# A change to a kernel

A Trainium2 kernel in Tile. Each change is traced through the code before it is run; then its result is given, and at the end why.

## The inputs

From the reference program:

~~~python
D_MODEL = 1024
BATCH = 1
SEQ = 256
DEPTH = 2
CHUNK = 64
N_MIXERS = 2
N_GLA_LAYERS = (DEPTH + 1) // 2
N_LRU_LAYERS = DEPTH // 2
EPS = 1e-6
GLA_HEADS = 4
GLA_DK = D_MODEL // 2 // GLA_HEADS
GLA_DV = D_MODEL // GLA_HEADS
GLA_QK = GLA_HEADS * GLA_DK
GLA_VD = GLA_HEADS * GLA_DV
GLA_GATE_RANK = 16
GLA_GATE_TAU = 16.0
GLA_IN = 2 * GLA_QK + 2 * GLA_VD + GLA_GATE_RANK
LRU_WIDTH = D_MODEL
LRU_BLOCKS = 4
LRU_BLOCK_W = LRU_WIDTH // LRU_BLOCKS
CONV_W = 4
LRU_C = 8.0
N_EXPERTS = 16
N_GROUPS = 4
EXPERTS_PER_GROUP = N_EXPERTS // N_GROUPS
TOP_K = 2
D_EXPERT = 512
kernel_name = "hybrid_gla_rglru_grouped_moe_adaln"
_drawn_inputs = setup_inputs
def setup_inputs(seed: int = 0) -> dict:
    key = jax.random.key(seed)
    ks = iter(jax.random.split(key, 40))
    f32 = jnp.float32
    def nrm(shape, scale):
        return jax.random.normal(next(ks), shape, f32) * scale
    def gain(shape):
        return 1.0 + nrm(shape, 0.05)
    D = D_MODEL
    p = {}
    p["x"] = nrm((BATCH, SEQ, D), 1.0)
    p["c"] = nrm((BATCH, D), 1.0)
    p["gla_w_in"] = nrm((N_GLA_LAYERS, D, GLA_IN), D ** -0.5)
    p["gla_w_gate_up"] = nrm((N_GLA_LAYERS, GLA_GATE_RANK, GLA_QK), GLA_GATE_RANK ** -0.5)
    p["gla_b_gate"] = nrm((N_GLA_LAYERS, GLA_QK), 0.1)
    p["gla_norm_g"] = gain((N_GLA_LAYERS, GLA_DV))
    p["gla_w_out"] = nrm((N_GLA_LAYERS, GLA_VD, D), GLA_VD ** -0.5)
    p["lru_w_in"] = nrm((N_LRU_LAYERS, D, 2 * LRU_WIDTH), D ** -0.5)
    p["lru_conv_w"] = nrm((N_LRU_LAYERS, CONV_W, LRU_WIDTH), CONV_W ** -0.5)
    p["lru_conv_b"] = nrm((N_LRU_LAYERS, LRU_WIDTH), 0.02)
    p["lru_w_r"] = nrm((N_LRU_LAYERS, LRU_BLOCKS, LRU_BLOCK_W, LRU_BLOCK_W), LRU_BLOCK_W ** -0.5)
    p["lru_b_r"] = nrm((N_LRU_LAYERS, LRU_BLOCKS, LRU_BLOCK_W), 0.02)
    p["lru_w_i"] = nrm((N_LRU_LAYERS, LRU_BLOCKS, LRU_BLOCK_W, LRU_BLOCK_W), LRU_BLOCK_W ** -0.5)
    p["lru_b_i"] = nrm((N_LRU_LAYERS, LRU_BLOCKS, LRU_BLOCK_W), 0.02)
    u = jax.random.uniform(next(ks), (N_LRU_LAYERS, LRU_WIDTH), f32, 0.9, 0.999)
    a_base = u ** (1.0 / LRU_C)
    p["lru_lambda"] = jnp.log(a_base) - jnp.log1p(-a_base)
    p["lru_w_out"] = nrm((N_LRU_LAYERS, LRU_WIDTH, D), LRU_WIDTH ** -0.5)
    p["router_w"] = nrm((D, N_EXPERTS), D ** -0.5)
    p["router_bias"] = nrm((N_EXPERTS,), 0.01)
    p["moe_w_gate"] = nrm((DEPTH, N_EXPERTS, D, D_EXPERT), D ** -0.5)
    p["moe_w_up"] = nrm((DEPTH, N_EXPERTS, D, D_EXPERT), D ** -0.5)
    p["moe_w_down"] = nrm((DEPTH, N_EXPERTS, D_EXPERT, D), D_EXPERT ** -0.5)
    p["norm_mix_g"] = gain((DEPTH, D))
    p["norm_ffn_g"] = gain((DEPTH, D))
    p["ada_w"] = nrm((DEPTH, D, 6 * D), 0.5 * D ** -0.5)
    p["ada_b"] = nrm((DEPTH, 6 * D), 0.02)
    p["final_norm_g"] = gain((D,))
    return p
def setup_inputs(seed=0):
    import zlib
    import numpy as np
    out = dict(_drawn_inputs(seed))
    spreads = {}
    factors = {'lru_conv_b': 2.69, 'lru_b_r': 64.0, 'lru_b_i': 8.0}
    for name, (base, spread) in spreads.items():
        noise = np.random.default_rng([zlib.crc32(name.encode()), seed]).standard_normal(out[name].shape)
        drawn = base * np.exp(spread * noise) if base else spread * noise
        out[name] = __import__('jax').numpy.asarray(drawn.astype(out[name].dtype))
    for name, factor in factors.items():
        out[name] = (out[name] * factor).astype(out[name].dtype)
    return out
~~~

## The kernel

This version passes the check below. Parts that the changes do not touch are left out, as marked.

~~~python
from contextlib import ExitStack
import concourse.bass as bass
import concourse.tile as tile
from concourse import mybir
from concourse.bass import ds
F32 = mybir.dt.float32
I32 = mybir.dt.int32
AF = mybir.ActivationFunctionType
OP = mybir.AluOpType
AX = mybir.AxisListType
PSUM = bass.MemoryType.PSUM
P = 128
D = 1024
S = 256
NM = S // P
DE = 512
NE = 16
NG = 4
EPS = 1e-6
BIG = 1e30
FAR = 4096.0
UNITS = [
# ... lines 23 to 31 left out
NS = 4
ND = NE - NS
SLOTS = 17
FILL = 400
class Stream:
    def __init__(self, pool, look):
        self.pool, self.look = pool, look
        self.fns, self.names, self.tiles = [], [], []
        self.at = 0
        self.also = {}
    def add(self, name, *fns):
        self.fns.extend(fns)
        self.names.extend([name] * len(fns))
    def ahead(self, n):
        while len(self.tiles) < min(n, len(self.fns)):
            if len(self.tiles) in self.also:
                self.also.pop(len(self.tiles))()
            t = self.pool.tile([P, 2048], F32, name="w")
            self.fns[len(self.tiles)](t)
            self.tiles.append(t)
    def get(self, name):
        assert self.names[self.at] == name, (self.names[self.at], name)
        self.ahead(self.at + self.look)
        t = self.tiles[self.at]
        self.tiles[self.at] = None
        self.at += 1
        return t
def trunk(ctx, tc, I, out):
    nc = tc.nc
    V, A, G, T = nc.vector, nc.scalar, nc.gpsimd, nc.tensor
    cst = ctx.enter_context(tc.tile_pool(name="cst", bufs=1))
    ring = ctx.enter_context(tc.tile_pool(name="ring", bufs=SLOTS))
    wk = ctx.enter_context(tc.tile_pool(name="wk", bufs=1))
    sm = ctx.enter_context(tc.tile_pool(name="sm", bufs=2))
    pp = ctx.enter_context(tc.tile_pool(name="pp", bufs=8, space=PSUM))
    stream = Stream(ring, SLOTS - 4)
    def bank():
        return pp.tile([P, 512], F32, name="ps")
    def big(name):
        return ring.tile([P, 2048], F32, name="w")
    def mid(name):
        return wk.tile([P, 1024], F32, name="mid", tag="mid", bufs=3)
    def s2(name):
        return sm.tile([P, 512], F32, name="s2", tag="s2", bufs=5)
    x = cst.tile([P, NM, D], F32, name="x")
    cond = cst.tile([P, 8], F32, name="cond")
# ... lines 78 to 80 left out
    tab = cst.tile([P, 512], F32, name="tab")
    V.memset(tab, 0.0)
    B_GATE, ADA_B, NORM, FINAL, GLA_G = 16, 17, 41, 49, 51
# ... lines 84 to 91 left out
    ident = cst.tile([P, P], F32, name="ident")
    one = cst.tile([P, 1], F32, name="one")
    ones = one.to_broadcast([P, P])
    after = cst.tile([P, P], F32, name="after")
    strict = cst.tile([P, P], F32, name="strict")
    chunk = cst.tile([P, 2], F32, name="chunk")
    iot = cst.tile([P, P], F32, name="iot")
    pid = cst.tile([P, 1], F32, name="pid")
# ... lines 100 to 102 left out
    V.tensor_scalar(ident, iot, pid, None, op0=OP.is_equal)
    V.tensor_scalar(strict, iot, pid, None, op0=OP.is_gt)
# ... lines 105 to 107 left out
    V.tensor_scalar(after, iot, pid, None, op0=OP.is_lt)
    V.memset(after[64:128, 0:64], 0.0)
    quad = cst.tile([P, 1], F32, name="quad")
# ... lines 111 to 113 left out
    half = cst.tile([P, 16], F32, name="half")
    V.memset(half, -0.5)
    utab = cst.tile([P, 8], F32, name="utab")
    G.iota(utab, pattern=[[P, 8]], base=0, channel_multiplier=0, allow_small_or_imprecise_dtypes=True)
    putab = cst.tile([P, 8], F32, name="putab")
    V.tensor_scalar(putab, utab, pid, None, op0=OP.add)
    desc = cst.tile([P, 16], F32, name="desc")
    V.tensor_scalar(desc, iot[:, 0:16], -1.0, 16.0, op0=OP.mult, op1=OP.add)
    rtab = cst.tile([P, 3, ND], F32, name="rtab")
    bc = cst.tile([P, 2, NE], F32, name="bc")
    be, ce = bc[:, 0], bc[:, 1]
    bc0 = cst.tile([P, 2, NE], F32, name="bc0")
    V.memset(bc0, 0.0)
    for u, unit in enumerate(UNITS):
        at = 0
        for kind, i, n in unit:
            b, c = (be[:, i:i + 1], ce[:, i:i + 1]) if kind == "s" else (rtab[:, 0, i:i + 1], rtab[:, 1, i:i + 1])
            G.memset(b, float(u * P + at * 32))
            G.memset(c, float(n * 32))
            if kind == "s":
                G.memset(bc0[:, 0, i:i + 1], float(u * P + at * 32))
                G.memset(bc0[:, 1, i:i + 1], float(n * 32))
            at += n
    G.iota(rtab[:, 2, :], pattern=[[1, ND]], base=NS, channel_multiplier=0, allow_small_or_imprecise_dtypes=True)
    rw = cst.tile([P, 8, NE], F32, name="rw")
    G.dma_start(rw.rearrange("p (h j) e -> p h (j e)", j=4), I["router_w"].rearrange("(h p j) e -> p h (j e)", p=P, j=4))
    rows = cst.tile([1, NE], F32, name="rows")
# ... lines 141 to 152 left out
    rb = cst.tile([P, NE], F32, name="rb")
    ps = bank()
    T.matmul(ps[:, 0:NE], ones[0:1, :], rows, start=True, stop=True)
    V.tensor_copy(rb, ps[:, 0:NE])
    def ada_piece(l, col, hh):
        def f(t):
            nc.sync.dma_start(t.rearrange("p (j n) -> p j n", j=4),
                              I["ada_w"][l].rearrange("(p j) n -> p j n", j=8)[:, 4 * hh:4 * hh + 4, col:col + 512])
        return f
    def ada_pieces(l, which, hf):
        return [ada_piece(l, which * D + 512 * hf, hh) for hh in range(2)]
    def k_piece(src, hh, col):
        def f(t):
            nc.sync.dma_start(t.rearrange("p (j n) -> p j n", j=4),
                              src[hh * 512:(hh + 1) * 512, col:col + 512].rearrange("(p j) n -> p j n", j=4))
        return f
    def row_piece(src, s):
        def f(t):
            nc.sync.dma_start(t.rearrange("p (j n) -> p j n", j=2),
                              src[s * 256:(s + 1) * 256, :].rearrange("(j p) n -> p j n", j=2))
        return f
    def gate_piece(src):
        def f(t):
            nc.sync.dma_start(t.rearrange("p (b n) -> p b n", b=8), src.rearrange("b (t p) n -> p (b t) n", p=P))
        return f
    order = [None, None]
    regs = {}
    def moe_piece(l, name, kind, i, s):
        src = I[name][l]
        n, j = (512, 4) if name != "moe_w_down" else (256, 2)
        def f(t):
            if kind == "s":
                a = src[i, s * n:(s + 1) * n, :].rearrange("(p j) n -> p (j n)", j=j)
            else:
                if (l, 0) not in regs:
                    for r in range(ND):
                        regs[l, r] = nc.sync.value_load(order[l][0:1, r:r + 1], min_val=NS, max_val=NE - 1)
                a = src[ds(regs[l, i], 1), s * n:(s + 1) * n, :].rearrange("o (p j) n -> (o p) (j n)", j=j)
            nc.sync.dma_start(t, a)
        return f
    def moe_pieces(l, unit):
        return [moe_piece(l, name, kind, i, s) for name in ("moe_w_gate", "moe_w_up", "moe_w_down")
                for s in range(2) for kind, i, n in unit]
# ... lines 196 to 216 left out
    def bcast_row(r, n=512):
        ps = bank()
        T.matmul(ps[:, 0:n], ident[:, r:r + 1].to_broadcast([P, P]), tab[:, 0:n], start=True, stop=True)
        d = s2("gain")
        A.copy(d[:, 0:n], ps[:, 0:n])
        return d[:, 0:n]
    tabT = cst.tile([P, 4, 64], F32, name="tabT")
    for j in range(4):
        ps = bank()
        T.transpose(ps[:, 0:P], tab.rearrange("r (p j) -> r j p", j=4)[:, j, :], ident)
        V.tensor_copy(tabT[:, j], ps[:, 0:64])
    ngT = cst.tile([P, 2], F32, name="ngT")
    ps = bank()
# ... lines 230 to 232 left out
    jobs, owed, mark = [], [], {}
    def fill(n=1):
        for _ in range(min(n, len(jobs))):
            l, which, hf, dst, gain = jobs.pop(0)
            r = ADA_B + l * 12 + which * 2 + hf
            wide = dst.shape[1] == D
            acc = dst[:, hf * 512:(hf + 1) * 512] if wide else sm.tile([P, 512], F32, name="acc", bufs=2)
            ws = [stream.get("a").rearrange("p (j n) -> p j n", j=4) for _ in range(2)]
            with tc.high_priority(offset=-FILL):
                for k in range(8):
                    w = ws[k // 4][:, k % 4]
                    if k:
                        V.scalar_tensor_tensor(acc, w, cond[:, k:k + 1], acc, op0=OP.mult, op1=OP.add)
                    else:
                        V.tensor_scalar(acc, w, cond[:, k:k + 1], None, op0=OP.mult)
                if wide:
                    V.scalar_tensor_tensor(acc, tab, ident[:, r:r + 1], acc, op0=OP.mult, op1=OP.add)
            if wide:
                owed.append((acc, None, None, None, ones))
            else:
                owed.append((acc, dst[:, 4 * hf:4 * hf + 4], r, gain + hf if gain is not None else None, ones))
    def fill_now():
        l, which, hf, dst, gain = jobs.pop(0)
        r = ADA_B + l * 12 + which * 2 + hf
        acc = sm.tile([P, 512], F32, name="acc", bufs=2)
        ps = bank()
        for hh in range(2):
            w = stream.get("a").rearrange("p (j n) -> p j n", j=4)
            for j in range(4):
                k = 4 * hh + j
                T.matmul(ps[32 * j:32 * j + 32], cond[:, k:k + 1].to_broadcast([P, 32]), w[:, j],
                         start=hh == 0, stop=hh == 1)
        A.copy(acc, ps)
        owed.append((acc, dst[:, 4 * hf:4 * hf + 4], r, gain + hf if gain is not None else None, quad))
    def settle(n=99):
        for _ in range(min(n, len(owed))):
            acc, dst, r, gain, sel = owed.pop(0)
            ps = bank()
            if dst is None:
                T.matmul(ps, sel, acc, start=True, stop=True)
                A.copy(acc, ps)
                continue
            av = acc.rearrange("q (p j) -> q j p", j=4)
            for j in range(4):
                T.matmul(ps[:, j:j + 1], av[:, j, :], sel[:, 0:1], start=True, stop=True)
            if gain is None:
                V.tensor_tensor(dst, ps[:, 0:4], tabT[:, :, r], op=OP.add)
            else:
                V.scalar_tensor_tensor(dst, ps[:, 0:4], 1.0, tabT[:, :, r], op0=OP.add, op1=OP.add)
                V.tensor_mul(dst, dst, tabT[:, :, gain])
    def scale_shift(l, i, by_half=False):
        g = cst.tile([P, 8], F32, name=f"gs{l}{i}")
        s = cst.tile([P, 8], F32, name=f"sh{l}{i}")
        both = [[(l, 3 * i + 1, hf, g, NORM + 4 * i + 2 * l) for hf in range(2)],
                [(l, 3 * i, hf, s, None) for hf in range(2)]]
        jobs.extend([both[v][hf] for hf in range(2) for v in range(2)] if by_half else both[0] + both[1])
        return g, s
    def gate_vec(l, i):
        g = wk.tile([P, D], F32, name="gate", bufs=2)
        jobs.extend((l, 3 * i + 2, hf, g, None) for hf in range(2))
        return g
    def stats(m):
        ss = sm.tile([P, 2], F32, name="ss")
        junk = s2("junk")
        for hf in range(2):
            A.activation(junk, x[:, m, hf * 512:(hf + 1) * 512], AF.Square, scale=1.0 / 32.0,
                         accum_out=ss[:, hf:hf + 1])
        r = sm.tile([P, 1], F32, name="rstd")
        V.scalar_tensor_tensor(r, ss[:, 0:1], EPS, ss[:, 1:2], op0=OP.add, op1=OP.add)
        G.tensor_tensor(r, r, half[:, 0:1], op=OP.pow)
        return r
    def new_h():
        return wk.tile([P, NM, D], F32, name="h"), wk.tile([P, 8, S], F32, name="hT")
    def scaled(h, m):
        r = stats(m)
        V.tensor_scalar(h[:, m, 0:512], x[:, m, 0:512], r, None, op0=OP.mult)
        A.activation(h[:, m, 512:D], x[:, m, 512:D], AF.Copy, scale=r)
    def bent(dst, src, k, gs):
        g, s = gs
        if k in (1, 3, 6):
            A.activation(dst, src, AF.Identity, scale=g[:, k:k + 1], bias=s[:, k:k + 1])
        else:
            b = V.tensor_scalar(dst, src, g[:, k:k + 1], s[:, k:k + 1], op0=OP.mult, op1=OP.add)
            mark["bent"] = b.ins
    def turn_h(h, hT, m, gs=None):
        hv = h[:, m, :].rearrange("t (b p j) -> t b j p", b=2, j=4)
        for b in range(2):
            ps = bank()
            for j in range(4):
                T.transpose(ps[:, j * P:(j + 1) * P], hv[:, b, j, :], ident)
            if gs is None:
                (A.copy if b == 0 else V.tensor_copy)(
                    hT[:, 4 * b:4 * b + 4, m * P:(m + 1) * P], ps.rearrange("p (j t) -> p j t", j=4))
            else:
                for j in range(4):
                    bent(hT[:, 4 * b + j, m * P:(m + 1) * P], ps[:, j * P:(j + 1) * P], 4 * b + j, gs)
    def norm(gs=None):
        h, hT = new_h()
        for m in range(NM):
            scaled(h, m)
            turn_h(h, hT, m, gs)
        return h, hT
    def out_route(yT, gate, gs, rest=None):
        w = [stream.get("o").rearrange("p (j n) -> p j n", j=2) for _ in range(4)]
        stream.look = SLOTS - 2
        h, hT = new_h()
        R = route_begin()
        def part(m, hf, between=None):
            sl = slice(hf * 512, (hf + 1) * 512)
            ps = bank()
            for k in range(8):
                if k == 4 and between:
                    between()
                T.matmul(ps, yT[:, k, m * P:(m + 1) * P], w[k // 2][:, k % 2, sl], start=k == 0, stop=k == 7)
            tmp = s2("tmp")
            V.tensor_mul(tmp, ps, gate[:, sl])
            V.tensor_add(x[:, m, sl], x[:, m, sl], tmp)
        late = len(jobs) > 2
        with tc.manual_schedule(engines={T.engine}):
            part(0, 0)
            part(0, 1)
            scaled(h, 0)
            if rest:
                rest()
            settle()
            part(1, 0)
            router(R, gs)
            turn_h(h, hT, 0)
            fill(2)
            part(1, 1, lambda: logits(R, hT, 0))
            stream.ahead(stream.at + SLOTS - 1)
            choose(R, 0)
            settle()
            scaled(h, 1)
            turn_h(h, hT, 1)
            xg, y, su = gather_begin(R)
            logits(R, hT, 1)
            gather(h, 0, one_hot(su, 0, "oh0")[0], R["gps"])
            choose(R, 1)
            route_count(R, 1)
            if late:
                fill_now()
            gather_end(R, h, xg, gs)
            if late:
                fill_now()
        R.update(xg=xg, y=y)
        return h, hT, R
    def tok_proj(hT, m, w):
        ps = bank()
        for k in range(8):
            T.matmul(ps, hT[:, k, m * P:(m + 1) * P], w[k // 4][:, k % 4, :], start=k == 0, stop=k == 7)
        return ps
    def get2():
        return [stream.get("i").rearrange("p (j n) -> p j n", j=4) for _ in range(2)]
    def gla(gs):
        h, hT = norm()
        v = big("v").rearrange("p (m n) -> p m n", m=2)
        la = mid("la").rearrange("p (m n) -> p m n", m=2)
        ed = mid("ed").rearrange("p (m n) -> p m n", m=2)
        def bend(b):
            fill_now()
            fill_now()
            settle()
            for k in range(4 * b, 4 * b + 4):
                bent(hT[:, k], hT[:, k], k, gs)
        pst = [[None] * NM for _ in range(3)]
        def half_proj(i, b):
            w = stream.get("i").rearrange("p (j n) -> p j n", j=4)
            for m in range(NM):
                if b == 0:
                    pst[i][m] = bank()
                for j in range(4):
                    T.matmul(pst[i][m], hT[:, 4 * b + j, m * P:(m + 1) * P], w[:, j], start=b == 0 and j == 0,
                             stop=b == 1 and j == 3)
# ... lines 407 to 410 left out
        ps = bank()
# ... lines 412 to 438 left out
        gam = sm.tile([P, 16], F32, name="gam", bufs=1)
# ... lines 440 to 471 left out
        def g_part(hf, m, w):
            ps = tok_proj(hT, m, w)
            d = sg[:, m, hf * 512:(hf + 1) * 512]
            A.activation(d, ps, AF.Silu)
        def o_part(m):
            pso = [bank(), bank()]
            ss = sm.tile([P, 4], F32, name="ss4")
# ... lines 479 to 489 left out
        def gated(m, hf, o, ss):
            for hd in (2 * hf, 2 * hf + 1):
                d = sg[:, m, hd * 256:(hd + 1) * 256]
                V.scalar_tensor_tensor(d, o[hd], ss[:, hd:hd + 1], d, op0=OP.mult, op1=OP.mult)
        oT = []
        def turn(m, hf):
            ps = bank()
            for j in range(4):
                k = 4 * hf + j
                T.transpose(ps[:, j * P:(j + 1) * P], sg[:, m, k * P:(k + 1) * P], ident)
            for b in range(2):
                dst = oT[0][:, 4 * hf + b:4 * hf + 4:2, m * P:(m + 1) * P]
                src = ps.rearrange("p (h b t) -> p b h t", h=2, b=2)[:, b]
                if b == 0:
                    A.activation(dst, src, AF.Copy, scale=ngT[:, b:b + 1])
                else:
                    V.tensor_scalar(dst, src, ngT[:, b:b + 1], None, op0=OP.mult)
# ... lines 507 to 526 left out
    def lru_consts():
        cv = cst.tile([P, 64], F32, name="cv")
        ps = bank()
# ... lines 530 to 532 left out
        e = sm.tile([P, 8], F32, name="lc_e", bufs=1)
        s = sm.tile([P, 8], F32, name="lc_s", bufs=1)
        q = sm.tile([P, 8], F32, name="lc_q", bufs=1)
        t = sm.tile([P, 8], F32, name="lc_t", bufs=1)
        A.activation(e, lam, AF.Abs)
        A.activation(e, e, AF.Exp, scale=-1.0)
        V.tensor_scalar(s, e, 2.0, None, op0=OP.add)
# ... lines 540 to 549 left out
        sp = cst.tile([P, 2, 8], F32, name="sp")
# ... lines 551 to 553 left out
    def lru(h, hT, cv, sp):
        xp = big("xp").rearrange("p (c t) -> p c t", c=8)
        xc = big("xc").rearrange("p (c t) -> p c t", c=8)
        def chan(w, ct):
            ps = bank()
            for k in range(8):
                T.matmul(ps[:, 0:S], w[k // 4][:, k % 4, ct * P:(ct + 1) * P], hT[:, k, :], start=k == 0, stop=k == 7)
            return ps[:, 0:S]
        for cc in range(2):
            w = get2()
            for ct in range(4):
                c = 4 * cc + ct
                A.copy(xp[:, c], chan(w, ct))
                V.tensor_scalar(xc[:, c], xp[:, c], cv[:, 24 + c:25 + c], cv[:, 32 + c:33 + c], op0=OP.mult, op1=OP.add)
                for j in range(1, 4):
                    V.scalar_tensor_tensor(xc[:, c, j:], xp[:, c, 0:S - j], cv[:, 24 - 8 * j + c:25 - 8 * j + c],
                                           xc[:, c, j:], op0=OP.mult, op1=OP.add)
        with tc.issue_after(mark["bent"]):
            fill()
        r = big("r").rearrange("p (c t) -> p c t", c=8)
        ig = xp
        th = big("th").rearrange("p (c t) -> p c t", c=8)
        def gates(dst, off):
            wg = stream.get("r").rearrange("p (b n) -> p b n", b=8)
            for b in range(4):
                for jt in range(2):
                    c = 2 * b + jt
                    ps = bank()
                    for it in range(2):
                        T.matmul(ps[:, 0:S], wg[:, 2 * b + it, jt * P:(jt + 1) * P], xc[:, 2 * b + it, :],
                                 start=it == 0, stop=it == 1)
                    A.activation(dst[:, c], ps[:, 0:S], AF.Sigmoid, bias=cv[:, off + c:off + c + 1])
# ... lines 586 to 600 left out
        gb = big("gb").rearrange("p (c t) -> p c t", c=8)
        for cc in range(2):
            w = get2()
            for ct in range(4):
                c = 4 * cc + ct
                A.activation(gb[:, c], chan(w, ct), AF.Gelu_apprx_tanh)
                V.tensor_mul(gb[:, c], xc[:, c], gb[:, c])
            fill((2, 3)[cc])
        settle(4)
        return gb
    def rt(name, *shape):
        return sm.tile([P, *shape], F32, name="r_" + name, bufs=1)
    def route_begin():
        A.activation(rt("pre", 1), half[:, 0:1], AF.Sigmoid)
        return dict(sc=rt("sc", NM, NE), oh=rt("oh", NM, 2, NE), ohs=rt("ohs", NM, NE), wv=rt("wv", NM, 2), ps=bank())
    def router(R, gs):
        g, s = gs
        w, b = rt("rw", 8, NE), sm.tile([1, NE], F32, name="r_rb", bufs=1)
        V.tensor_tensor(w, rw, g[:, :, None].to_broadcast([P, 8, NE]), op=OP.mult)
        for k in range(8):
            T.matmul(R["ps"][0:1, 3 * NE:4 * NE], s[:, k:k + 1], rw[:, k, :], start=k == 0, stop=k == 7)
        V.tensor_copy(b, R["ps"][0:1, 3 * NE:4 * NE])
        R.update(rw=w, rb=b)
    def logits(R, hT, m):
        ps = bank()
        T.matmul(ps[:, 0:NE], ones[0:1, :], R["rb"], start=True, stop=False)
        for k in range(8):
            T.matmul(ps[:, 0:NE], hT[:, k, m * P:(m + 1) * P], R["rw"][:, k, :], start=False, stop=k == 7)
        A.activation(R["sc"][:, m], ps[:, 0:NE], AF.Sigmoid)
    def choose(R, m):
        sc, oh, ohs = R["sc"][:, m], R["oh"][:, m], R["ohs"][:, m]
        sel, pr, gs, goh = rt("sel", NE), rt("pr", NG, 6), rt("gs", NG), rt("goh", NG)
        V.tensor_add(sel, sc, rb)
        s4 = sel.rearrange("p (g k) -> p g k", k=4)
        V.tensor_add(pr[:, :, 0:3], s4[:, :, 0:3], s4[:, :, 1:4])
        V.tensor_add(pr[:, :, 3:5], s4[:, :, 0:2], s4[:, :, 2:4])
        V.tensor_add(pr[:, :, 5:6], s4[:, :, 0:1], s4[:, :, 3:4])
        V.tensor_reduce(gs, pr, axis=AX.X, op=OP.max)
        def first_max(src, n, dst):
            mx = rt("mx", 1)
            V.tensor_reduce(mx, src, axis=AX.X, op=OP.max)
            V.scalar_tensor_tensor(dst, src, mx, desc[:, 16 - n:16], op0=OP.is_equal, op1=OP.mult)
            V.tensor_reduce(mx, dst, axis=AX.X, op=OP.max)
            V.tensor_scalar(dst, dst, mx, None, op0=OP.is_equal)
        first_max(gs, NG, goh)
        V.tensor_scalar(goh, goh, BIG, -BIG, op0=OP.mult, op1=OP.add)
        V.tensor_tensor(s4, s4, goh[:, :, None].to_broadcast([P, NG, 4]), op=OP.add)
        first_max(sel, NE, oh[:, 0])
        V.scalar_tensor_tensor(sel, oh[:, 0], -4.0 * BIG, sel, op0=OP.mult, op1=OP.add)
        first_max(sel, NE, oh[:, 1])
        V.tensor_add(ohs, oh[:, 0], oh[:, 1])
    def route_count(R, m):
        ps = R["ps"]
        if m == 0:
            T.matmul(ps[:, 0:NE], strict, R["ohs"][:, 0], start=True, stop=True)
        else:
            T.matmul(ps[:, NE:2 * NE], ones, R["ohs"][:, 0], start=True, stop=False)
            T.matmul(ps[:, NE:2 * NE], strict, R["ohs"][:, 1], start=False, stop=True)
            T.matmul(ps[:, 2 * NE:3 * NE], ones, R["ohs"][:, 0], start=True, stop=False)
            T.matmul(ps[:, 2 * NE:3 * NE], ones, R["ohs"][:, 1], start=False, stop=True)
    def slots(R, tab, name, ms):
        n = len(ms)
        m0 = ms[0]
        pos = R["ps"][:, m0 * NE:(m0 + n) * NE].rearrange("p (m e) -> p m e", m=n)
        ov, sl = rt("ov" + name, n, NE), rt(f"sl{n}", n, NE)
        pw, sv, su = rt(f"pw{n}", n, 2, NE), rt("sv" + name, n * 2), rt("su" + name, n * 2, 8)
        V.tensor_tensor(ov, pos, tab[:, 1, None, :].to_broadcast([P, n, NE]), op=OP.is_ge)
        V.tensor_tensor(sl, pos, tab[:, 0, None, :].to_broadcast([P, n, NE]), op=OP.add)
        V.scalar_tensor_tensor(sl, ov, FAR, sl, op0=OP.mult, op1=OP.add)
        V.tensor_tensor(pw, R["oh"][:, m0:m0 + n], sl[:, :, None, :].to_broadcast([P, n, 2, NE]), op=OP.mult)
        V.tensor_reduce(sv, pw.rearrange("p m c e -> p (m c) e"), axis=AX.X, op=OP.add)
        V.tensor_tensor(su, sv[:, :, None].to_broadcast([P, 2 * n, 8]), utab[:, None, :].to_broadcast([P, 2 * n, 8]),
                        op=OP.subtract)
        return ov, sv, su
    def one_hot(su, u, name):
        oh = sm.tile([P, P], F32, name=name)
        V.tensor_scalar(oh, iot, su[:, 0, u:u + 1], None, op0=OP.is_equal)
        return oh, V.scalar_tensor_tensor(oh, iot, su[:, 1, u:u + 1], oh, op0=OP.is_equal, op1=OP.add)
    def gather(h, m, oh, ps):
        hv = h[:, m, :].rearrange("t (b p j) -> t b j p", b=2, j=4)
        for k in range(8):
            b, j = k // 4, k % 4
            T.matmul(ps[b][:, j * P:(j + 1) * P], hv[:, b, j, :], oh, start=m == 0 and j == 0, stop=m == 1 and j == 3,
                     skip_group_check=True)
    def gather_begin(R):
        xy = big("xy")
        R["gps"] = [bank(), bank()]
        route_count(R, 0)
        return xy[:, 0:D].rearrange("p (j t) -> p j t", j=8), xy[:, D:2 * D], slots(R, bc0, "0", [0])[2]
    def gather_copy(ps, xg, gs):
        for k in range(8):
            bent(xg[:, k], ps[k // 4][:, (k % 4) * P:(k % 4 + 1) * P], k, gs)
    def gather_end(R, h, xg, gs):
        oh, R["first"] = one_hot(slots(R, bc0, "1", [1])[2], 0, "oh1")
        gather(h, 1, oh, R["gps"])
        gather_copy(R["gps"], xg, gs)
    def route_order(l, R):
        cnt = rt("cnt", NE)
        V.tensor_copy(cnt, R["ps"][:, 2 * NE:3 * NE])
        key, cmp, rank = rt("key", ND), rt("cmp", ND, ND), rt("rank", ND)
        V.scalar_tensor_tensor(key, cnt[:, NS:], 16.0, desc[:, NS:], op0=OP.mult, op1=OP.add)
        V.tensor_tensor(cmp, key[:, None, :].to_broadcast([P, ND, ND]), key[:, :, None].to_broadcast([P, ND, ND]),
                        op=OP.is_gt)
        V.tensor_reduce(rank, cmp, axis=AX.X, op=OP.add)
        V.tensor_tensor(cmp, rank[:, :, None].to_broadcast([P, ND, ND]),
                        iot[:, None, 0:ND].to_broadcast([P, ND, ND]), op=OP.is_equal)
        prod, ordf = rt("prod", ND, ND), rt("ordf", ND)
        V.tensor_mul(prod, cmp.rearrange("p e r -> p r e"), rtab[:, 2, None, :].to_broadcast([P, ND, ND]))
        V.tensor_reduce(ordf, prod, axis=AX.X, op=OP.add)
        ordi = sm.tile([1, ND], I32, name="r_ordi")
        V.tensor_copy(ordi, ordf[0:1])
        order[l] = ordi
        return cnt, cmp, prod
    def route_end(R, cnt, cmp, prod):
        for i, dst in ((0, be), (1, ce)):
            V.tensor_mul(prod, cmp, rtab[:, i, None, :].to_broadcast([P, ND, ND]))
            V.tensor_reduce(dst[:, NS:], prod, axis=AX.X, op=OP.add)
        ov, sv, su = slots(R, bc, "", [0, 1])
        pw, den, wv = rt("pw2", NM, 2, NE), rt("den", NM), R["wv"]
        V.tensor_tensor(pw, R["oh"], R["sc"][:, :, None, :].to_broadcast([P, NM, 2, NE]), op=OP.mult)
        V.tensor_reduce(wv.rearrange("p m c -> p (m c)"), pw.rearrange("p m c e -> p (m c) e"), axis=AX.X, op=OP.add)
        V.tensor_add(den, wv[:, :, 0], wv[:, :, 1])
# ... lines 723 to 725 left out
        V.tensor_tensor(ovf, cnt, ce, op=OP.is_gt)
        V.tensor_reduce(fl, ovf, axis=AX.X, op=OP.max)
        fli = sm.tile([1, 1], I32, name="r_fli")
# ... lines 729 to 734 left out
        R.update(ov=ov, su=su, dg=dg, flag=fli)
    def spread(R):
        sr = mid("sr")
        for q in range(2):
            ps = bank()
            T.matmul(ps, ones, R["dg"][:, 4 * q:4 * q + 4].rearrange("p q t -> p (q t)"), start=True, stop=True)
            A.copy(sr[:, q * 512:(q + 1) * 512], ps)
        R["sr"] = sr.rearrange("p (q t) -> p q t", q=4)
    def moe(l, h, hT, R, gs, g2, more=None):
        def prepare(u, su):
            xy = big("xy")
            xg = xy[:, 0:D].rearrange("p (j t) -> p j t", j=8)
            ps = [bank(), bank()]
            for m in range(NM):
                gather(h, m, one_hot(su[:, 2 * m:2 * m + 2], u, f"oh{m}")[0], ps)
            gather_copy(ps, xg, gs)
            return xg, xy[:, D:2 * D]
        def weigh(u):
            sr = R["sr"]
            wt = s2("wt").rearrange("p (c t) -> p c t", c=2)
            for c in range(2):
                V.scalar_tensor_tensor(wt[:, c], sr[:, c], putab[:, u:u + 1], sr[:, 2 + c], op0=OP.is_equal, op1=OP.mult)
            V.tensor_add(wt[:, 0], wt[:, 0], wt[:, 1])
            return wt[:, 0]
        def groups(unit):
            w = min(n for _, _, n in unit)
            w = {1: 1, 2: 2, 4: 4}[w]
            res, at = [], 0
            for i, (_, _, n) in enumerate(unit):
                for q in range(0, n, w):
                    res.append((i, (at + q) * 32, w * 32))
                at += n
            return res
        def up_proj(unit, xg):
            ps = bank()
            for s in range(2):
                w = [stream.get("u").rearrange("p (j n) -> p j n", j=4) for _ in unit]
                for j in range(4):
                    k = 4 * s + j
                    for i, p0, n in groups(unit):
                        T.matmul(ps[p0:p0 + n], xg[:, k, p0:p0 + n], w[i][:, j, :], start=k == 0, stop=k == 7)
            return ps
        def down_proj(unit, aT):
            ps = [bank(), bank()]
            for s in range(2):
                w = [stream.get("u").rearrange("p (j n) -> p j n", j=2) for _ in unit]
                for j in range(2):
                    k = 2 * s + j
                    for hf in range(2):
                        for i, p0, n in groups(unit):
                            T.matmul(ps[hf][p0:p0 + n], aT[:, k, p0:p0 + n], w[i][:, j, hf * 512:(hf + 1) * 512],
                                     start=k == 0, stop=k == 3)
            return ps
        def scatter(y, wt):
            for m in range(NM):
                for hf in range(2):
                    sl = slice(hf * 512, (hf + 1) * 512)
                    ps = bank()
                    T.matmul(ps, wt[:, m * P:(m + 1) * P], y[:, sl], start=True, stop=True)
                    V.tensor_add(x[:, m, sl], x[:, m, sl], ps)
        def overflow():
            flag = nc.values_load(R["flag"][0:1, 0:1], min_val=0, max_val=1)
            with tc.If(flag > 0):
                co = sm.tile([P, NM, NE], F32, name="o_co", bufs=1)
                c2 = sm.tile([P, NM, NE], F32, name="o_c2", bufs=1)
                for m in range(NM):
                    V.tensor_scalar(co[:, m], R["oh"][:, m, 0], R["wv"][:, m, 0:1], None, op0=OP.mult)
                    V.scalar_tensor_tensor(c2[:, m], R["oh"][:, m, 1], R["wv"][:, m, 1:2], co[:, m],
                                           op0=OP.mult, op1=OP.add)
                V.tensor_mul(co, c2, R["ov"])
                for k in range(8):
                    bent(hT[:, k], hT[:, k], k, gs)
                with tc.For_i(0, NE, 1) as e:
                    def load(name, n, j, q):
                        t = wk.tile([P, NM, D], F32, name="h").rearrange("p m n -> p (m n)")
                        nc.sync.dma_start(t, I[name][l][ds(e, 1), q * n:(q + 1) * n, :]
                                          .rearrange("o (p j) n -> (o p) (j n)", j=j))
                        return t.rearrange("p (j n) -> p j n", j=j)
                    cc = sm.tile([P, NM], F32, name="o_cc", bufs=1)
# ... lines 814 to 853 left out
        with tc.issue_after(R["first"].ins):
            o = route_order(l, R)
        with tc.issue_after(mark["bent"]):
            route_end(R, *o)
        pend = None
        for u, unit in enumerate(UNITS):
            if u == len(UNITS) - 1:
                overflow()
            pg = up_proj(unit, xg)
            if u == 0:
                spread(R)
            settle()
            if u == 1 and more:
                more()
            if pend:
                scatter(*pend)
            pu = up_proj(unit, xg)
            act = s2("act")
            A.activation(act, pg, AF.Silu)
            V.tensor_mul(act, act, pu)
            if u + 1 < len(UNITS):
                xg, yn = prepare(u + 1, R["su"])
            wt = weigh(u)
            ps = bank()
            av = act.rearrange("t (b p j) -> t b j p", b=2, j=2)
            for k in range(4):
                T.transpose(ps[:, k * P:(k + 1) * P], av[:, k // 2, k % 2, :], ident)
            aT = s2("aT").rearrange("p (k t) -> p k t", k=4)
            A.copy(aT, ps.rearrange("p (k t) -> p k t", k=4))
            py = down_proj(unit, aT)
# ... lines 884 to 889 left out
    gs = scale_shift(0, 0, by_half=True)
# ... lines 891 to 896 left out
    h, hT, R = out_route(oT, g1, gf, rest)
    moe(0, h, hT, R, gf, g2)
    stream.look = SLOTS - 4
    h, hT = norm(gn)
# ... lines 901 to 904 left out
    h, hT, R = out_route(yT, g1, gf)
    fg = []
    def final_gain():
        fg.append(wk.tile([P, D], F32, name="gate", bufs=2))
        for hf in range(2):
            V.tensor_copy(fg[0][:, hf * 512:(hf + 1) * 512], bcast_row(FINAL + hf))
# ... lines 911 to 915 left out
        for hf in range(2):
# ... lines 917 to 919 left out
_INS = ["x", "c", "gla_w_in", "gla_w_gate_up", "gla_b_gate", "gla_norm_g", "gla_w_out", "lru_w_in", "lru_conv_w",
# ... lines 921 to 923 left out
def kernel(**inputs):
# ... lines 925 to 929 left out
    for name in _INS:
        a = np.ascontiguousarray(inputs[name])
        arrays[f"in_{name}_dram"] = a
        aps[name] = nc.dram_tensor(f"in_{name}_dram", a.shape, mybir.dt.from_np(a.dtype), kind="ExternalInput").ap()
    out = nc.dram_tensor("out_0_dram", (1, S, D), F32, kind="ExternalOutput").ap()
# ... lines 935 to 939 left out
~~~

## The check

Each version is built for the chip and then run in the instruction-level simulator with its race detector on. The run must end, and the outputs must be finite and agree with the reference within bounds. A version can fail by a data race, a semaphore race, a deadlock, NaN or inf, wrong values, a read of memory that it has not written, or a refusal by the build. The simulator fills memory that was never written with NaN and refuses most reads of bytes that still belong to an earlier tile. Tile gives a tile its slot at its first write; tiles of one tag take their slots in the order in which the code first writes them, while other ready work may be reordered; a deadlock over slots is found when the kernel is built.

## Change 1, to the kernel above

~~~diff
--- before.py
+++ after.py
@@ -119,6 +119,10 @@
     V.tensor_scalar(putab, utab, pid, None, op0=OP.add)
     desc = cst.tile([P, 16], F32, name="desc")
     V.tensor_scalar(desc, iot[:, 0:16], -1.0, 16.0, op0=OP.mult, op1=OP.add)
+    low = cst.tile([P, 4, 4], F32, name="low")
+    V.memset(low, 0.0)
+    for k in range(1, 4):
+        V.memset(low[:, k, 0:k], 1.0)
     rtab = cst.tile([P, 3, ND], F32, name="rtab")
     bc = cst.tile([P, 2, NE], F32, name="bc")
     be, ce = bc[:, 0], bc[:, 1]
@@ -251,10 +255,11 @@
                 owed.append((acc, None, None, None, ones))
             else:
                 owed.append((acc, dst[:, 4 * hf:4 * hf + 4], r, gain + hf if gain is not None else None, ones))
-    def fill_now():
+    def fill_now(acc=None):
         l, which, hf, dst, gain = jobs.pop(0)
         r = ADA_B + l * 12 + which * 2 + hf
-        acc = sm.tile([P, 512], F32, name="acc", bufs=2)
+        if acc is None:
+            acc = sm.tile([P, 512], F32, name="acc", bufs=2)
         ps = bank()
         for hh in range(2):
             w = stream.get("a").rearrange("p (j n) -> p j n", j=4)
@@ -303,8 +308,7 @@
         return r
     def new_h():
         return wk.tile([P, NM, D], F32, name="h"), wk.tile([P, 8, S], F32, name="hT")
-    def scaled(h, m):
-        r = stats(m)
+    def scaled(h, m, r):
         V.tensor_scalar(h[:, m, 0:512], x[:, m, 0:512], r, None, op0=OP.mult)
         A.activation(h[:, m, 512:D], x[:, m, 512:D], AF.Copy, scale=r)
     def bent(dst, src, k, gs):
@@ -314,9 +318,9 @@
         else:
             b = V.tensor_scalar(dst, src, g[:, k:k + 1], s[:, k:k + 1], op0=OP.mult, op1=OP.add)
             mark["bent"] = b.ins
-    def turn_h(h, hT, m, gs=None):
+    def turn_h(h, hT, m, gs=None, halves=(0, 1)):
         hv = h[:, m, :].rearrange("t (b p j) -> t b j p", b=2, j=4)
-        for b in range(2):
+        for b in halves:
             ps = bank()
             for j in range(4):
                 T.transpose(ps[:, j * P:(j + 1) * P], hv[:, b, j, :], ident)
@@ -329,7 +333,7 @@
     def norm(gs=None):
         h, hT = new_h()
         for m in range(NM):
-            scaled(h, m)
+            scaled(h, m, stats(m))
             turn_h(h, hT, m, gs)
         return h, hT
     def out_route(yT, gate, gs, rest=None):
@@ -337,44 +341,49 @@
         stream.look = SLOTS - 2
         h, hT = new_h()
         R = route_begin()
-        def part(m, hf, between=None):
+        def part(m, hf, between={}):
             sl = slice(hf * 512, (hf + 1) * 512)
             ps = bank()
             for k in range(8):
-                if k == 4 and between:
-                    between()
+                if k in between:
+                    between[k]()
                 T.matmul(ps, yT[:, k, m * P:(m + 1) * P], w[k // 2][:, k % 2, sl], start=k == 0, stop=k == 7)
             tmp = s2("tmp")
             V.tensor_mul(tmp, ps, gate[:, sl])
             V.tensor_add(x[:, m, sl], x[:, m, sl], tmp)
+        def first():
+            turn_h(x, hT, 0, halves=[1])
+            stats_of[0] = stats(0)
+            scaled(h, 0, stats_of[0])
         late = len(jobs) > 2
+        stats_of = [None, None]
         with tc.manual_schedule(engines={T.engine}):
             part(0, 0)
-            part(0, 1)
-            scaled(h, 0)
+            part(0, 1, {3: lambda: turn_h(x, hT, 0, halves=[0])})
             if rest:
                 rest()
-            settle()
-            part(1, 0)
+            settle(2)
             router(R, gs)
-            turn_h(h, hT, 0)
+            part(1, 0, {3: first, 6: lambda: logits(R, hT, 0, stats_of[0])})
+            choose(R, 0)
             fill(2)
-            part(1, 1, lambda: logits(R, hT, 0))
+            part(1, 1, {3: lambda: turn_h(x, hT, 1, halves=[0]), 5: lambda: logits(R, hT, 1, None, halves=[0]),
+                        7: lambda: route_count(R, 0)})
             stream.ahead(stream.at + SLOTS - 1)
-            choose(R, 0)
-            settle()
-            scaled(h, 1)
-            turn_h(h, hT, 1)
+            r = stats(1)
+            if late:
+                accs = mid("acc")
+                fill_now(accs[:, 0:512])
+            turn_h(x, hT, 1, halves=[1])
+            logits(R, hT, 1, r, halves=[1])
             xg, y, su = gather_begin(R)
-            logits(R, hT, 1)
-            gather(h, 0, one_hot(su, 0, "oh0")[0], R["gps"])
+            scaled(h, 1, r)
+            gather(h, 0, one_hot(su, 0)[0], R["gps"])
             choose(R, 1)
             route_count(R, 1)
             if late:
-                fill_now()
+                fill_now(accs[:, 512:1024])
             gather_end(R, h, xg, gs)
-            if late:
-                fill_now()
         R.update(xg=xg, y=y)
         return h, hT, R
     def tok_proj(hT, m, w):
@@ -566,9 +575,11 @@
                 A.copy(xp[:, c], chan(w, ct))
                 V.tensor_scalar(xc[:, c], xp[:, c], cv[:, 24 + c:25 + c], cv[:, 32 + c:33 + c], op0=OP.mult, op1=OP.add)
                 for j in range(1, 4):
-                    V.scalar_tensor_tensor(xc[:, c, j:], xp[:, c, 0:S - j], cv[:, 24 - 8 * j + c:25 - 8 * j + c],
-                                           xc[:, c, j:], op0=OP.mult, op1=OP.add)
-        with tc.issue_after(mark["bent"]):
+                    b = V.scalar_tensor_tensor(xc[:, c, j:], xp[:, c, 0:S - j], cv[:, 24 - 8 * j + c:25 - 8 * j + c],
+                                               xc[:, c, j:], op0=OP.mult, op1=OP.add)
+                if c == 4:
+                    mark["conv"] = b.ins
+        with tc.issue_after(mark["conv"]):
             fill()
         r = big("r").rearrange("p (c t) -> p c t", c=8)
         ig = xp
@@ -615,50 +626,58 @@
         return dict(sc=rt("sc", NM, NE), oh=rt("oh", NM, 2, NE), ohs=rt("ohs", NM, NE), wv=rt("wv", NM, 2), ps=bank())
     def router(R, gs):
         g, s = gs
-        w, b = rt("rw", 8, NE), sm.tile([1, NE], F32, name="r_rb", bufs=1)
+        w, b, bb = rt("rw", 8, NE), sm.tile([1, NE], F32, name="r_b", bufs=1), rt("bb", NE)
         V.tensor_tensor(w, rw, g[:, :, None].to_broadcast([P, 8, NE]), op=OP.mult)
+        at = R["ps"][:, 3 * NE:4 * NE]
         for k in range(8):
-            T.matmul(R["ps"][0:1, 3 * NE:4 * NE], s[:, k:k + 1], rw[:, k, :], start=k == 0, stop=k == 7)
-        V.tensor_copy(b, R["ps"][0:1, 3 * NE:4 * NE])
-        R.update(rw=w, rb=b)
-    def logits(R, hT, m):
-        ps = bank()
-        T.matmul(ps[:, 0:NE], ones[0:1, :], R["rb"], start=True, stop=False)
-        for k in range(8):
-            T.matmul(ps[:, 0:NE], hT[:, k, m * P:(m + 1) * P], R["rw"][:, k, :], start=False, stop=k == 7)
-        A.activation(R["sc"][:, m], ps[:, 0:NE], AF.Sigmoid)
+            T.matmul(at[0:1], s[:, k:k + 1], rw[:, k, :], start=k == 0, stop=k == 7)
+        V.tensor_copy(b, at[0:1])
+        T.matmul(at, ones[0:1, :], b, start=True, stop=True)
+        V.tensor_copy(bb, at)
+        R.update(rw=w, bb=bb, lg=[bank() for _ in range(NM)])
+    def logits(R, hT, m, r, halves=(0, 1)):
+        ps = R["lg"][m][:, 0:NE]
+        for b in halves:
+            for k in range(4 * b, 4 * b + 4):
+                T.matmul(ps, hT[:, k, m * P:(m + 1) * P], R["rw"][:, k, :], start=k == 0, stop=k == 7)
+        if 1 in halves:
+            z = rt("z", NE)
+            V.scalar_tensor_tensor(z, ps, r, R["bb"], op0=OP.mult, op1=OP.add)
+            A.activation(R["sc"][:, m], z, AF.Sigmoid)
     def choose(R, m):
         sc, oh, ohs = R["sc"][:, m], R["oh"][:, m], R["ohs"][:, m]
-        sel, pr, gs, goh = rt("sel", NE), rt("pr", NG, 6), rt("gs", NG), rt("goh", NG)
+        sel, pr, gs, goh, mx = rt("sel", NE), rt("pr", NG, 6), rt("gs", NG), rt("goh", NG), rt("mx", 1)
+        rank = rt("rank4", NG, 4)
+        gt, eq = [rt(n, ND * ND)[:, 0:NE * 4].rearrange("p (g k j) -> p g k j", g=NG, k=4) for n in ("cmp", "prod")]
         V.tensor_add(sel, sc, rb)
         s4 = sel.rearrange("p (g k) -> p g k", k=4)
-        V.tensor_add(pr[:, :, 0:3], s4[:, :, 0:3], s4[:, :, 1:4])
-        V.tensor_add(pr[:, :, 3:5], s4[:, :, 0:2], s4[:, :, 2:4])
-        V.tensor_add(pr[:, :, 5:6], s4[:, :, 0:1], s4[:, :, 3:4])
+        pv = pr[:, :, 0:4].rearrange("p g (a b) -> p g a b", a=2)
+        V.tensor_tensor(pv, s4[:, :, 0:2, None].to_broadcast([P, NG, 2, 2]),
+                        s4[:, :, None, 2:4].to_broadcast([P, NG, 2, 2]), op=OP.add)
+        V.tensor_add(pr[:, :, 4:6], s4[:, :, 0:4:2], s4[:, :, 1:4:2])
+        sk, sj = (s4[:, :, :, None].to_broadcast([P, NG, 4, 4]), s4[:, :, None, :].to_broadcast([P, NG, 4, 4]))
+        V.tensor_tensor(gt, sj, sk, op=OP.is_gt)
         V.tensor_reduce(gs, pr, axis=AX.X, op=OP.max)
-        def first_max(src, n, dst):
-            mx = rt("mx", 1)
-            V.tensor_reduce(mx, src, axis=AX.X, op=OP.max)
-            V.scalar_tensor_tensor(dst, src, mx, desc[:, 16 - n:16], op0=OP.is_equal, op1=OP.mult)
-            V.tensor_reduce(mx, dst, axis=AX.X, op=OP.max)
-            V.tensor_scalar(dst, dst, mx, None, op0=OP.is_equal)
-        first_max(gs, NG, goh)
-        V.tensor_scalar(goh, goh, BIG, -BIG, op0=OP.mult, op1=OP.add)
-        V.tensor_tensor(s4, s4, goh[:, :, None].to_broadcast([P, NG, 4]), op=OP.add)
-        first_max(sel, NE, oh[:, 0])
-        V.scalar_tensor_tensor(sel, oh[:, 0], -4.0 * BIG, sel, op0=OP.mult, op1=OP.add)
-        first_max(sel, NE, oh[:, 1])
-        V.tensor_add(ohs, oh[:, 0], oh[:, 1])
+        V.tensor_tensor(eq, sj, sk, op=OP.is_equal)
+        V.tensor_reduce(mx, gs, axis=AX.X, op=OP.max)
+        V.tensor_tensor(eq, eq, low[:, None].to_broadcast([P, NG, 4, 4]), op=OP.mult)
+        V.scalar_tensor_tensor(goh, gs, mx, desc[:, 16 - NG:16], op0=OP.is_equal, op1=OP.mult)
+        V.tensor_add(gt, gt, eq)
+        V.tensor_reduce(mx, goh, axis=AX.X, op=OP.max)
+        V.tensor_reduce(rank, gt, axis=AX.X, op=OP.add)
+        V.tensor_scalar(goh, goh, mx, None, op0=OP.is_equal)
+        gb = goh[:, :, None].to_broadcast([P, NG, 4])
+        for dst, n, op in ((ohs, 2.0, OP.is_lt), (oh[:, 0], 0.0, OP.is_equal), (oh[:, 1], 1.0, OP.is_equal)):
+            V.scalar_tensor_tensor(dst.rearrange("p (g k) -> p g k", k=4), rank, n, gb, op0=op, op1=OP.mult)
     def route_count(R, m):
         ps = R["ps"]
         if m == 0:
-            T.matmul(ps[:, 0:NE], strict, R["ohs"][:, 0], start=True, stop=True)
+            for q, t in enumerate((strict, ones, ones)):
+                T.matmul(ps[:, q * NE:(q + 1) * NE], t, R["ohs"][:, 0], start=q == 0, stop=q == 0, skip_group_check=True)
         else:
-            T.matmul(ps[:, NE:2 * NE], ones, R["ohs"][:, 0], start=True, stop=False)
-            T.matmul(ps[:, NE:2 * NE], strict, R["ohs"][:, 1], start=False, stop=True)
-            T.matmul(ps[:, 2 * NE:3 * NE], ones, R["ohs"][:, 0], start=True, stop=False)
-            T.matmul(ps[:, 2 * NE:3 * NE], ones, R["ohs"][:, 1], start=False, stop=True)
-    def slots(R, tab, name, ms):
+            for q, t in ((1, strict), (2, ones)):
+                T.matmul(ps[:, q * NE:(q + 1) * NE], t, R["ohs"][:, 1], start=False, stop=True, skip_group_check=True)
+    def slots(R, tab, name, ms, first=False):
         n = len(ms)
         m0 = ms[0]
         pos = R["ps"][:, m0 * NE:(m0 + n) * NE].rearrange("p (m e) -> p m e", m=n)
@@ -669,11 +688,13 @@
         V.scalar_tensor_tensor(sl, ov, FAR, sl, op0=OP.mult, op1=OP.add)
         V.tensor_tensor(pw, R["oh"][:, m0:m0 + n], sl[:, :, None, :].to_broadcast([P, n, 2, NE]), op=OP.mult)
         V.tensor_reduce(sv, pw.rearrange("p m c e -> p (m c) e"), axis=AX.X, op=OP.add)
+        if first:
+            return ov, sv, sv[:, :, None]
         V.tensor_tensor(su, sv[:, :, None].to_broadcast([P, 2 * n, 8]), utab[:, None, :].to_broadcast([P, 2 * n, 8]),
                         op=OP.subtract)
         return ov, sv, su
-    def one_hot(su, u, name):
-        oh = sm.tile([P, P], F32, name=name)
+    def one_hot(su, u):
+        oh = sm.tile([P, P], F32, name="onehot", bufs=3)
         V.tensor_scalar(oh, iot, su[:, 0, u:u + 1], None, op0=OP.is_equal)
         return oh, V.scalar_tensor_tensor(oh, iot, su[:, 1, u:u + 1], oh, op0=OP.is_equal, op1=OP.add)
     def gather(h, m, oh, ps):
@@ -685,26 +706,26 @@
     def gather_begin(R):
         xy = big("xy")
         R["gps"] = [bank(), bank()]
-        route_count(R, 0)
-        return xy[:, 0:D].rearrange("p (j t) -> p j t", j=8), xy[:, D:2 * D], slots(R, bc0, "0", [0])[2]
+        return xy[:, 0:D].rearrange("p (j t) -> p j t", j=8), xy[:, D:2 * D], slots(R, bc0, "0", [0], True)[2]
     def gather_copy(ps, xg, gs):
         for k in range(8):
             bent(xg[:, k], ps[k // 4][:, (k % 4) * P:(k % 4 + 1) * P], k, gs)
     def gather_end(R, h, xg, gs):
-        oh, R["first"] = one_hot(slots(R, bc0, "1", [1])[2], 0, "oh1")
+        oh, R["first"] = one_hot(slots(R, bc0, "1", [1], True)[2], 0)
         gather(h, 1, oh, R["gps"])
         gather_copy(R["gps"], xg, gs)
     def route_order(l, R):
         cnt = rt("cnt", NE)
         V.tensor_copy(cnt, R["ps"][:, 2 * NE:3 * NE])
-        key, cmp, rank = rt("key", ND), rt("cmp", ND, ND), rt("rank", ND)
+        key, rank = rt("key", ND), rt("rank", ND)
+        cmp, prod = [rt(n, ND * ND).rearrange("p (e r) -> p e r", e=ND) for n in ("cmp", "prod")]
         V.scalar_tensor_tensor(key, cnt[:, NS:], 16.0, desc[:, NS:], op0=OP.mult, op1=OP.add)
         V.tensor_tensor(cmp, key[:, None, :].to_broadcast([P, ND, ND]), key[:, :, None].to_broadcast([P, ND, ND]),
                         op=OP.is_gt)
         V.tensor_reduce(rank, cmp, axis=AX.X, op=OP.add)
         V.tensor_tensor(cmp, rank[:, :, None].to_broadcast([P, ND, ND]),
                         iot[:, None, 0:ND].to_broadcast([P, ND, ND]), op=OP.is_equal)
-        prod, ordf = rt("prod", ND, ND), rt("ordf", ND)
+        ordf = rt("ordf", ND)
         V.tensor_mul(prod, cmp.rearrange("p e r -> p r e"), rtab[:, 2, None, :].to_broadcast([P, ND, ND]))
         V.tensor_reduce(ordf, prod, axis=AX.X, op=OP.add)
         ordi = sm.tile([1, ND], I32, name="r_ordi")
@@ -746,7 +767,7 @@
             xg = xy[:, 0:D].rearrange("p (j t) -> p j t", j=8)
             ps = [bank(), bank()]
             for m in range(NM):
-                gather(h, m, one_hot(su[:, 2 * m:2 * m + 2], u, f"oh{m}")[0], ps)
+                gather(h, m, one_hot(su[:, 2 * m:2 * m + 2], u)[0], ps)
             gather_copy(ps, xg, gs)
             return xg, xy[:, D:2 * D]
         def weigh(u):
@@ -778,16 +799,15 @@
             ps = [bank(), bank()]
             for s in range(2):
                 w = [stream.get("u").rearrange("p (j n) -> p j n", j=2) for _ in unit]
-                for j in range(2):
+                for j, hf in ((0, 0), (0, 1), (1, 0), (1, 1)) if s == 0 else ((0, 0), (1, 0), (0, 1), (1, 1)):
                     k = 2 * s + j
-                    for hf in range(2):
-                        for i, p0, n in groups(unit):
-                            T.matmul(ps[hf][p0:p0 + n], aT[:, k, p0:p0 + n], w[i][:, j, hf * 512:(hf + 1) * 512],
-                                     start=k == 0, stop=k == 3)
+                    for i, p0, n in groups(unit):
+                        T.matmul(ps[hf][p0:p0 + n], aT[:, k, p0:p0 + n], w[i][:, j, hf * 512:(hf + 1) * 512],
+                                 start=k == 0, stop=k == 3)
             return ps
         def scatter(y, wt):
-            for m in range(NM):
-                for hf in range(2):
+            for hf in range(2):
+                for m in range(NM):
                     sl = slice(hf * 512, (hf + 1) * 512)
                     ps = bank()
                     T.matmul(ps, wt[:, m * P:(m + 1) * P], y[:, sl], start=True, stop=True)
@@ -802,8 +822,6 @@
                     V.scalar_tensor_tensor(c2[:, m], R["oh"][:, m, 1], R["wv"][:, m, 1:2], co[:, m],
                                            op0=OP.mult, op1=OP.add)
                 V.tensor_mul(co, c2, R["ov"])
-                for k in range(8):
-                    bent(hT[:, k], hT[:, k], k, gs)
                 with tc.For_i(0, NE, 1) as e:
                     def load(name, n, j, q):
                         t = wk.tile([P, NM, D], F32, name="h").rearrange("p m n -> p (m n)")
@@ -865,6 +883,8 @@
             settle()
             if u == 1 and more:
                 more()
+            if u in (3, 4):
+                turn_h(h, hT, u - 3, gs)
             if pend:
                 scatter(*pend)
             pu = up_proj(unit, xg)
~~~

### Trace

1. The hunks in order.
- `low`: new constant [P,4,4], 64 B per partition.
- `fill_now(acc=None)`: accumulator may come from outside.
- `scaled` takes `r`; `turn_h` takes `halves`; `norm` adapted.
- `out_route`: transposes `x` instead of `h` into `hT`, reorders T, `settle(2)`, drops the second settle, accumulators from tag `mid`.
- `lru`: fill ordered behind `mark["conv"]`.
- `router`/`logits`: `bb` in SBUF, two banks in `R["lg"]`.
- `choose`: rank within group, tags `cmp`, `prod`, `rank4`.
- `route_count`: start only on the first matmul; `slots(first)`; `one_hot` on one tag with 3 buffers.
- `route_order`: flat `cmp`, `prod`.
- `down_proj` and `scatter` loop orders.
- `overflow` loses its `bent` loop; `moe` gains `turn_h(h, hT, u - 3, gs)`.

2. Does `hT` of raw `x` give the same logits? Old: sum of (x·r)·(rw·g) plus s·rw. New: `V.scalar_tensor_tensor(z, ps, r, R["bb"], op0=OP.mult, op1=OP.add)`, with `ps` = x·(rw·g) and `bb` the broadcast of s·rw. `r` is [P,1] per token, and tokens are the partitions of `ps`. Both give r·x·g·rw + s·rw; closed by that line.

3. Is each half of `x` final when transposed? `turn_h(x, hT, 0, halves=[0])` reads columns 0:512 of m=0, written by `V.tensor_add` of `part(0, 0)`. `first` runs inside `part(1, 0)` and reads 512:1024 from `part(0, 1)`. For m=1, half 0 comes inside `part(1, 1)` after `part(1, 0)`, and half 1 after `part(1, 1)`. With T in code order none waits for a later matmul: each depends on V work for an already finished bank.

4. Accumulation in `R["lg"][m]`: `start=k == 0, stop=k == 7`. For m=1, k=0..3 run at trip 5 of `part(1, 1)`, and k=4..7 after it. The bank belongs to that tile alone, so another tile's start cannot clear its bits. `r=None` in the first call is not used because `if 1 in halves` is false. No fault there.

5. `R["ps"]` bits. `router` writes columns 48:64, first on partition 0, then on all partitions with start=True; V copies `bb`. `route_count(R, 0)`: q=0 starts on columns 0:16. The Trainium skill's PSUM page says a first matmul clears bits, not data, over the whole bank in the quadrants written. q=1 and q=2 with start=False then find clear bits at 16:32 and 32:48 and overwrite. m=1 adds `strict` to 16:32 and `ones` to 32:48. Columns 0:16 stay strict·oh0. Results: positions for m=0, positions for m=1 offset by the m=0 count, and totals. These match the old three groups. The order is fixed by `manual_schedule(engines={T.engine})`; `skip_group_check=True` stands on the three matmuls with open groups. The values are right.

6. `choose`. `pv` forms pairs (0,2),(0,3),(1,2),(1,3); the stepped add forms (0,1),(2,3): all six. `gt[k,j]` = s[j]>s[k]; `low[k,j]`=1 for j<k, so equal earlier entries also beat k. The rank therefore runs 0..3 with ties to the lower index, as the old `desc` weighting. `goh` uses `desc[:, 12:16]` = 4,3,2,1; the first maximum wins. Ranks 0, 1 and <2 times `goh` give `oh[:,0]`, `oh[:,1]`, `ohs`. Each is written before `route_count` or `slots` reads it.
Shapes: `cmp` holds 144 elements and 64 are used, as [P,4,4,4]. Three free dimensions on `tensor_tensor` also occur in `pw` with [P,2,2,16] of the version that passes. All operands are SBUF, partition 0.

7. Tags `cmp` and `prod` have one buffer. `choose(0)`, `choose(1)` and `route_order` write them in that order, and each tile's last reader (`rank` reduce, `gt` add) precedes the next first write. `route_order` hands `cmp`, `prod` to `route_end` before any other choose. No cycle appears.

8. With `first=True` the tile `su` is made but never written, and `sv[:, :, None]` is returned. `one_hot` takes `su[:, 0, 0:1]` and `su[:, 1, 0:1]`; old `su` column 0 was sv − 0. Same numbers, and nobody reads the unwritten tile.

9. Does `settle(2)` leave `g` or `s` unwritten for `router`? Layer 1: `lru` fills 1 + 2 + 3 = 6, and `settle(4)` leaves 2, if the list was empty on entry; then `settle(2)` finishes them. Layer 0 depends on left-out lines of `gla` and `rest`; `acc` has two buffers. This cannot be fully closed. The dropped second settle leaves the two jobs of `fill(2)` owed until `settle()` at u=0 of `moe`. The late jobs use `accs`, so `acc` is not needed for more than two.

10. `mid` has 3 buffers: `accs` first, `sr` later in `spread`; `accs` ends at the u=0 settle, which does not need `sr`. No cycle.

11. Ring, 17 slots. `stream.ahead(at+16)` makes tiles 0..15 relative to `at`. The first late `fill_now` asks for 15 and 16: nothing new. The second asks for 17 and 18: tiles 16 and 17. Tiles 0 and 1 are then consumed, so 2..17 are 16 live, and `xy`, written in `gather_end`, is the 17th. Both fills now precede `xy`'s write and it still fits exactly, once the `o` weights, `yT` and the four tiles of `fill(2)` are released. Those four are read by V alone, which waits for no later T work. The reach of the stream before `route_order` sets `order[l]` is also unchanged.

12. PSUM banks: at the peak `R["ps"]`, `lg` 2, `gps` 2 make five; part, transpose and `fill_now` banks drain through A or V without later T. Eight suffice.

13. New `hT` is first written in `part(0, 1)`, before `rest()`, where previously it came after. A `rest` that read the old `hT` could collide if that read depended on the new tile's write, as tag `hT` has one buffer. The lines are left out; no printed line shows such a read.

14. `overflow` now needs bent `hT`. `turn_h` at u=3 and 4 rewrites both halves from `h`; `overflow()` comes at the top of the last trip. That requires six units or more; the list is left out, spans nine lines with its bracket, and `utab` has eight columns. `h` is still held then, since `prepare` reads it.

15. `mark["conv"]` is set at c=4 before the `issue_after`; its V instruction needs only weights fetched before `fill`. `down_proj`: for s=0 both halves start at k=0, for s=1 both stop at k=3. `one_hot` with 3 buffers: each is consumed by its own gather. These hold.

16. Weighing: no printed line fails. The riskiest new access is `route_count`'s start=False matmuls on a shared bank, closed by the q=0 start in T's fixed order. Remaining doubt: `settle(2)` and `rest` in layer 0, a deadlock or unwritten read. The forecast is a pass.

Verdict before the run: it passes the check (chance of passing: 77 in 100).

### Result

The version passed the check.

## Why change 1 passed

A near version deadlocked:

~~~text
DeadlockException: Deadlock detected!
Tile h_2463 (needed by I-2447, BassTileLoopBlock from kernel.py::828) is waiting for a slot of tag 'h' (without tag= or offset=, a tile's tag is its name) of pool 'wk' (bufs=1); all of that tag's slots are held by h_858.
If the tiles on a line above must be live at the same time, raise bufs= for their tag or give some of them another tag.
  line 956, in kernel: with tile.TileContext(nc) as tc, ExitStack() as ctx:
~~~

From that version to this one:

~~~diff
--- before.py
+++ after.py
@@ -673,7 +673,6 @@
         ps = R["ps"]
         if m == 0:
-            T.matmul(ps[:, 0:NE], strict, R["ohs"][:, 0], start=True, stop=True)
-            for q in (1, 2):
-                T.matmul(ps[:, q * NE:(q + 1) * NE], ones, R["ohs"][:, 0], start=True, stop=False, skip_group_check=True)
+            for q, t in enumerate((strict, ones, ones)):
+                T.matmul(ps[:, q * NE:(q + 1) * NE], t, R["ohs"][:, 0], start=q == 0, stop=q == 0, skip_group_check=True)
         else:
             for q, t in ((1, strict), (2, ones)):
@@ -824,6 +823,4 @@
                                            op0=OP.mult, op1=OP.add)
                 V.tensor_mul(co, c2, R["ov"])
-                for m in range(NM):
-                    turn_h(h, hT, m, gs)
                 with tc.For_i(0, NE, 1) as e:
                     def load(name, n, j, q):
@@ -887,4 +884,6 @@
             if u == 1 and more:
                 more()
+            if u in (3, 4):
+                turn_h(h, hT, u - 3, gs)
             if pend:
                 scatter(*pend)
~~~

The easiest place to break is the slot of tag `h`. In `overflow`, `load` inside `tc.For_i` writes a new `wk.tile([P, NM, D], F32, name="h")`, and that tag has one buffer. The normalized `h` must therefore be free before the loop block needs it.

In `moe`, the printed lines of the passing version read `h` only outside `tc.If`: in `prepare`, whose last call comes one trip before `overflow()`, and under `if u in (3, 4):` with `turn_h(h, hT, u - 3, gs)`. That leaves `hT` bent for `overflow` without touching `h` there, provided the left-out `UNITS` has at least six entries.

The near version put `turn_h(h, hT, m, gs)` inside `tc.If`, just ahead of the loop. The message names this: `h_2463`, needed by the loop block, waits for a slot held by `h_858`. An `If` is scheduled as one unit, so `h_858`, read within it, is likely not released until the `If` ends, while the loop inside needs the slot. The message gives tag, pool and holder; that release point is inferred.

The kernel before the change was protected because `bent(hT[:, k], hT[:, k], k, gs)` read `hT`, never `h`. The deciding rule, one slot per buffer of a tag, comes from the code and the message. The near version gives no program, so nothing reaches a chip.

The trace in hindsight. The forecast was right. Step 5 decided the values; step 14 saw that `turn_h` replaces the bending but never asked whether `h` is free for `load`, the risk the near run shows.

Step 5, "stands on the three matmuls with open groups": the flag stands on five, three for m=0 and two for m=1.

Step 11, "2..17 are 16 live": each `fill_now` takes two tiles, so after both the live ones are 4..17, fourteen, and `xy` is the fifteenth; "fits exactly" is therefore false too.

Steps 9, 13 and 14 rested on left-out lines. The pass settles the doubts of steps 9 and 13 for this build and simulation. It supports six or more units, since a later read of `h` would probably hold its slot.

To carry over. When work moves into or out of a conditional block, check that no tile written before the block and read inside it shares a single-buffer tag with a tile first written by a loop in the same block.
